# A change to a kernel

A Trainium2 kernel in Tile. Each change is traced through the code before it is run; then its result is given, and at the end why.

## The inputs

From the reference program:

~~~python
D_MODEL = 1024
BATCH = 1
SEQ = 128
DEPTH = 2
DEC_BATCH = 1
DEC_SEQ = 512
PAST_LEN = 256
GRID_W = 64
EPS = 1e-6
H_RET = 4
DK_RET = 64
DV_RET = 128
RET_W = H_RET * DV_RET
RET_CHUNK = 64
H_MLA = 8
Q_LORA = 384
KV_LORA = 256
D_NOPE = 64
D_ROPE = 32
D_VMLA = 64
MLA_W = H_MLA * D_VMLA
ROPE_BASE = 10000.0
Q_BLOCK = 128
F_GROUPS = 4
F_GROUP_W = 128
FOURIER_W = F_GROUPS * F_GROUP_W
N_BRANCH = 3
BRANCH_W = 512
SPLITS = [H_RET * DK_RET, H_RET * DK_RET, RET_W, RET_W,
          Q_LORA, KV_LORA, D_ROPE, MLA_W,
          FOURIER_W, FOURIER_W,
          N_BRANCH * D_MODEL]
IN_W = 256 + 256 + 512 + 512 + 384 + 256 + 32 + 512 + 512 + 512 + 3 * D_MODEL
kernel_name = "hybrid_diffusion_retention_mla_fourier_step"
_drawn_inputs = setup_inputs
def setup_inputs(seed: int = 0) -> dict:
    key = jax.random.key(seed)
    ks = jax.random.split(key, 20)
    f32 = jnp.float32
    nrm = lambda k, shape, s: jax.random.normal(k, shape, f32) * s
    gam = 1.0 - 2.0 ** (-5.0 - jnp.arange(H_RET, dtype=f32))
    logit = jnp.log(gam) - jnp.log1p(-gam)
    return {
        "x_prompt": nrm(ks[0], (BATCH, SEQ, D_MODEL), 1.0),
        "x_sample": nrm(ks[1], (DEC_BATCH, DEC_SEQ, D_MODEL), 1.0),
        "cache_ckv": nrm(ks[2], (DEC_BATCH, DEPTH, PAST_LEN, KV_LORA), 1.0),
        "cache_krope": nrm(ks[3], (DEC_BATCH, DEPTH, PAST_LEN, D_ROPE), 1.0),
        "state_ret": nrm(ks[4], (DEC_BATCH, DEPTH, 2, H_RET, DK_RET, DV_RET), 0.5),
        "c": nrm(ks[5], (DEC_BATCH, D_MODEL), 1.0),
        "c_ctx": nrm(ks[6], (D_MODEL,), 1.0),
        "norm_g": 1.0 + nrm(ks[7], (DEPTH, D_MODEL), 0.02),
        "w_mod": nrm(ks[8], (DEPTH, D_MODEL, 3 * D_MODEL), 0.3 * D_MODEL ** -0.5),
        "b_mod": nrm(ks[9], (DEPTH, 3 * D_MODEL), 0.01),
        "w_in": nrm(ks[10], (DEPTH, D_MODEL, IN_W), D_MODEL ** -0.5),
        "ret_decay_logit": logit[None, None, :] + nrm(ks[11], (DEPTH, 2, H_RET), 0.05),
        "q_norm_g": 1.0 + nrm(ks[12], (DEPTH, Q_LORA), 0.02),
        "w_q_up": nrm(ks[13], (DEPTH, Q_LORA, H_MLA * (D_NOPE + D_ROPE)), Q_LORA ** -0.5),
        "kv_norm_g": 1.0 + nrm(ks[14], (DEPTH, KV_LORA), 0.02),
        "w_kv_up": nrm(ks[15], (DEPTH, KV_LORA, H_MLA * (D_NOPE + D_VMLA)), KV_LORA ** -0.5),
        "w_branch": nrm(ks[16], (DEPTH, N_BRANCH, BRANCH_W, D_MODEL), BRANCH_W ** -0.5),
        "w_out": nrm(ks[17], (DEPTH, D_MODEL, D_MODEL), D_MODEL ** -0.5),
        "final_norm_g": 1.0 + nrm(ks[18], (D_MODEL,), 0.02),
    }
def setup_inputs(seed=0):
    import zlib
    import numpy as np
    out = dict(_drawn_inputs(seed))
    spreads = {}
    factors = {'cache_ckv': 8.0,
     'cache_krope': 8.0,
     'state_ret': 4.03,
     'q_norm_g': 8.0,
     'w_q_up': 5.618,
     'kv_norm_g': 2.993,
     'w_kv_up': 3.063,
     'final_norm_g': 2.898}
    for name, (base, spread) in spreads.items():
        noise = np.random.default_rng([zlib.crc32(name.encode()), seed]).standard_normal(out[name].shape)
        drawn = base * np.exp(spread * noise) if base else spread * noise
        out[name] = __import__('jax').numpy.asarray(drawn.astype(out[name].dtype))
    for name, factor in factors.items():
        out[name] = (out[name] * factor).astype(out[name].dtype)
    return out
~~~

## The kernel

This version passes the check below. Parts that the changes do not touch are left out, as marked.

~~~python
import numpy as np
from contextlib import ExitStack
import concourse.bass as bass
import concourse.tile as tile
from concourse import mybir
from concourse.masks import make_identity
F32 = mybir.dt.float32
F32R = mybir.dt.float32r
AF = mybir.ActivationFunctionType
ALU = mybir.AluOpType
AX = mybir.AxisListType
P = 128
D = 1024
NK = 8
T = 512
TP = 128
TT = 640
NT = 5
DEPTH = 2
EPS = 1e-6
PAST = 256
KEYS = PAST + TT
C_RQ, C_RK, C_RV, C_RZ, C_LAT = 0, 256, 512, 1024, 1536
C_MZ, C_FU, C_FZ, C_GL = 2208, 2720, 3232, 3744
SCALE = 96.0 ** -0.5
def build(nc, tc, A, O):
    PE, ACT, DVE, POOL = nc.tensor, nc.scalar, nc.vector, nc.gpsimd
    root = ExitStack()
    def pool(stack, name, bufs=1, **kw):
        return stack.enter_context(tc.tile_pool(name=name, bufs=bufs, reuse_waits="tile", **kw))
# ... lines 31 to 42 stand in the diff
        return sb.rearrange("p (h n) -> p h n", h=2)
    def split(hi, lo, src, scale=None, heng=None, leng=None):
        (heng or ACT)
        if scale is None:
            if heng is DVE or heng is POOL:
                heng.tensor_copy(hi, src)
            else:
                ACT.copy(hi, src)
            (leng or DVE).tensor_tensor(lo, src, hi.bitcast(F32), op=ALU.subtract)
        else:
            ACT.mul(hi, src, scale)
            DVE.scalar_tensor_tensor(lo, src, scale, hi.bitcast(F32), op0=ALU.mult, op1=ALU.subtract)
    def mm3(out, ah, al, bh, bl, first, last):
        PE.matmul(out, ah, bh, start=first, stop=False)
        PE.matmul(out, ah, bl, start=False, stop=False)
        PE.matmul(out, al, bh, start=False, stop=last)
    def wraw(view, a, n):
        raw = wp.tile([P, 1024], F32, name="raw", tag="raw", bufs=2)
        rv = raw[:, : a * n].rearrange("p (a n) -> p a n", a=a)
        nc.sync.dma_start(rv, view)
        return rv
    def wtiles(a, n):
        hi = wp.tile([P, 1024], F32R, name="wh", tag="wh", bufs=4)
        lo = wp.tile([P, 1024], F32R, name="wl", tag="wl", bufs=4)
        return (hi[:, : a * n].rearrange("p (a n) -> p a n", a=a),
                lo[:, : a * n].rearrange("p (a n) -> p a n", a=a))
    def wload(view, a, n):
        rv = wraw(view, a, n)
        hi, lo = wtiles(a, n)
        split(hi, lo, rv, leng=POOL)
        return hi, lo
    def rows(w, k0, nk, c0, n):
        return w[k0 * P:(k0 + nk) * P, c0:c0 + n].rearrange("(k p) n -> p k n", p=P)
    ident = cp.tile([P, P], F32, name="ident")
# ... lines 77 to 79 left out
    mhalf = cp.tile([P, 16], F32, name="mhalf")
# ... lines 81 to 95 left out
    lg = cp.tile([P, 16], F32, name="lg")
# ... lines 97 to 106 left out
    ACT.activation(cth, cT, AF.Tanh, scale=0.5)
    DVE.scalar_tensor_tensor(cth, cth, 1.0, cT, op0=ALU.add, op1=ALU.mult)
# ... lines 109 to 112 left out
    ACT.activation(ey, ab, AF.Exp, scale=-1.0)
    DVE.tensor_scalar(ab, ey, 2.0, None, op0=ALU.add)
    DVE.reciprocal(ab, ab)
    DVE.tensor_tensor(ey, ey, ab, op=ALU.mult)
    DVE.tensor_tensor(ab, ey, ey, op=ALU.mult)
    pl = cp.tile([P, 16], F32, name="pl")
    DVE.memset(pl, 1.0 / 19.0)
    for n in (17, 15, 13, 11, 9, 7, 5, 3, 1):
        DVE.tensor_tensor(pl, pl, ab, op=ALU.mult)
        DVE.tensor_scalar(pl, pl, 1.0 / n, None, op0=ALU.add)
# ... lines 123 to 131 stand in the diff
    ACT.activation(dec, dec, AF.Exp)
    modT = [cp.tile([P, 24, 2], F32, name=f"modT{l}") for l in range(DEPTH)]
    def mod(l, b, mp_, nk=2, bufs=2):
        ps = sm()
        for j in range(NK // nk):
            rv = mp_.tile([P, nk, 512], F32, name="mraw", tag="mraw", bufs=bufs)
            nc.sync.dma_start(rv, A["w_mod"][l].rearrange("(p k) n -> p k n", k=NK)[:, nk * j:nk * j + nk, 512 * b:512 * b + 512])
            for i in range(nk):
                k = nk * j + i
# ... lines 141 to 147 stand in the diff
            PE.matmul(po[:, 2 * j:2 * j + 2], mp[:, j * P:(j + 1) * P], sel, start=True, stop=True)
        bt = vT[:, 16 + 24 * l + 4 * b:20 + 24 * l + 4 * b]
        DVE.tensor_tensor(modT[l][:, 4 * b:4 * b + 4, :], po[:, 0:8].rearrange("p (n c) -> p n c", c=2),
                          bt.unsqueeze(2).to_broadcast([P, 4, 2]), op=ALU.add)
        if b in (2, 3):
            n0 = 4 * (b - 2)
# ... lines 154 to 156 left out
    hh = [hp.tile([P, TT], F32R, name=f"hh{k}") for k in range(NK)]
    hl = [hp.tile([P, TT], F32R, name=f"hl{k}") for k in range(NK)]
    om = [hp.tile([P, TT], F32, name=f"om{w}") for w in range(4)]
    xd = [[dp.tile([P, TT], F32, name=f"xd{l}_{d}") for d in range(NK)] for l in range(DEPTH)]
    def rms_bcast(tp, xts):
        S = tp.tile([P, TT], F32, name="nS", tag="nS", bufs=1)
# ... lines 163 to 169 left out
        ps = sm()
# ... lines 171 to 181 left out
    def make_h(l, tp, xts):
        R = rms_bcast(tp, xts)
        for d in range(NK):
            u = tp.tile([P, TT], F32, name="nu", tag="ntmp", bufs=2)
            for c, s in ((0, slice(0, T)), (1, slice(T, TT))):
                DVE.scalar_tensor_tensor(u[:, s], xts[d][:, s], modT[l][:, 8 + d, c:c + 1], R[:, s],
                                         op0=ALU.mult, op1=ALU.mult)
                bias = modT[l][:, d, c:c + 1]
# ... lines 190 to 192 left out
    PASSES = ((0, 0), (0, 1), (1, 0))
    def gemmT(ps, ws, xs, nk, first=True, last=True):
# ... lines 195 to 199 left out
    def inT(l, c0):
        w = wload(rows(A["w_in"][l], 0, NK, c0, P), NK, P)
        ps = big()
        gemmT(ps, w, (hh, hl), NK)
        return ps
    def inN(l, c0):
        ws = [wload(rows(A["w_in"][l], 4 * i, 4, c0, 256), 4, 256) for i in range(2)]
        for t in range(NT):
            ps = sm()
            ts_ = slice(t * P, (t + 1) * P)
            for k in range(NK):
# ... lines 211 to 221 stand in the diff
        for hf in range(2):
            c0 = C_LAT + 336 * hf
            pa = big()
            acc = [sm()[:, 0:336], sm()[:, 0:336], sm()[:, 0:336], pa[:, 0:336], pa[:, 512:848]]
            for k0, nk in ((0, 3), (3, 3), (6, 2)):
                wh, wl = wload(rows(A["w_in"][l], k0, nk, c0, 336), nk, 336)
# ... lines 228 to 240 left out
        DVE.tensor_scalar(ss[:, 1, :], ss[:, 1, :], 1.0 / 256, EPS, op0=ALU.mult, op1=ALU.add)
        POOL.tensor_tensor(ss, ss, mhalf[:, 0:10].rearrange("p (a b) -> p a b", a=2), op=ALU.pow)
        DVE.tensor_scalar(ss[:, 0, :], ss[:, 0, :], SCALE, None, op0=ALU.mult)
        gkv = ap.tile([P, 256], F32, name="gkv")
        nc.sync.dma_start(gkv, A["kv_norm_g"][l].partition_broadcast(P))
        ckh = ap.tile([P, 2, KEYS], F32R, name="ckh")
        ckl = ap.tile([P, 2, KEYS], F32R, name="ckl")
        kth = [ap.tile([96, KEYS], F32R, name=f"kth{i}") for i in range(3)]
# ... lines 249 to 255 stand in the diff
                nc.sync.dma_start(cn, A["cache_ckv"][0, l, kt * P:(kt + 1) * P, :])
                nc.sync.dma_start(kr[:, 64:96], A["cache_krope"][0, l, kt * P:(kt + 1) * P, :])
            else:
                t = kt - 2
                DVE.scalar_tensor_tensor(cn, lat[t][:, 384:640], ss[:, 1, t:t + 1], gkv, op0=ALU.mult, op1=ALU.mult)
                src = lat[t][:, 640:672]
# ... lines 262 to 276 left out
        for k in range(3):
            rv = wraw(A["w_q_up"][l, k * P:(k + 1) * P, :].unsqueeze(1), 1, 768)
            hi, lo = wtiles(1, 768)
# ... lines 280 to 302 left out
        wkv = []
        for k in range(2):
            rv = wraw(A["w_kv_up"][l, k * P:(k + 1) * P, :].unsqueeze(1), 1, 1024)
            hi, lo = wtiles(1, 1024)
            s = rv.rearrange("p a (h two e) -> p (a two) h e", two=2, e=64)
            hv = hi.rearrange("p a (two h e) -> p (a two) h e", two=2, e=64)
            lv = lo.rearrange("p a (two h e) -> p (a two) h e", two=2, e=64)
# ... lines 310 to 392 stand in the diff
        DVE.tensor_tensor(out, po[0:64, :n], tmp[:, :n], op=ALU.add)
    def softmax(ap, Sv, n, total):
        nm = ap.tile([P, 1], F32, name="nm", tag="nm", bufs=3)
        DVE.tensor_reduce(nm, Sv, axis=AX.XY if len(Sv.shape) == 3 else AX.X, op=ALU.max, negate=True)
        pt = ap.tile([P, 768], F32, name="pt", tag="pt", bufs=2)
        pv = h2(pt) if len(Sv.shape) == 3 else pt[:, :n]
        ACT.activation(pv, Sv, AF.Exp, bias=nm, accum_out=total)
        return pt
# ... lines 401 to 408 stand in the diff
                o = 16 * r + 8 * two
                i = 16 * r + 8 * (1 - two)
# ... lines 411 to 423 stand in the diff
        s0h = rp.tile([P, 4, P], F32R, name="s0h")
        s0l = rp.tile([P, 4, P], F32R, name="s0l")
        split(s0h, s0l, s0)
        vh = [rp.tile([P, 512], F32R, name=f"vh{t}") for t in range(NT)]
        vl = [rp.tile([P, 512], F32R, name=f"vl{t}") for t in range(NT)]
# ... lines 429 to 446 stand in the diff
            DVE.tensor_copy(kn, ps[:, :P])
            kw = rp.tile([P, 2, 2, 64], F32, name="kw", tag="kw", bufs=1)
            for e in range(2):
                for d in range(2):
                    DVE.tensor_scalar(kw[:, e, d, :], kn[:, 64 * e:64 * e + 64], dec[:, l, d, 2 * pr + e:2 * pr + e + 1],
                                      None, op0=ALU.mult)
            kwh = rp.tile([P, 2, P], F32R, name="kwh", tag="kwh", bufs=1)
            kwl = rp.tile([P, 2, P], F32R, name="kwl", tag="kwl", bufs=1)
# ... lines 455 to 538 stand in the diff
            un = [None] * 4
            for t, ps in inN(l, C_FU + 256 * ch):
                if t < 4:
                    un[t] = fp.tile([P, 256], F32, name=f"un{t}", tag=f"un{t}", bufs=2)
                    ACT.copy(un[t], ps)
                else:
# ... lines 545 to 551 stand in the diff
                    DVE.tensor_tensor(f, un[s], un[s + 2], op=op)
# ... lines 553 to 559 stand in the diff
                U = sm()
# ... lines 561 to 567 stand in the diff
                uh = fp.tile([P, 512], F32R, name="uh", tag="uh", bufs=2)
                ul = fp.tile([P, 512], F32R, name="ul", tag="ul", bufs=2)
                split(uh, ul, U, scale=1.0 / 256)
                V = big()
                Cs, Ss = (cf[0][:, 0, 0:P], cf[1][:, 0, 0:P]), (cf[0][:, 0, P:256], cf[1][:, 0, P:256])
                mm3(V[:, 0:256], Cs[0], Cs[1], uh[:, 0:256], ul[:, 0:256], True, True)
                mm3(V[:, 512:768], Ss[0], Ss[1], uh[:, 256:512], ul[:, 256:512], True, True)
# ... lines 575 to 585 left out
                Up = sm()
                mm3(Up[:, :256], uph[:, gs], upl[:, gs], tp_[0][:, 0, :], tp_[1][:, 0, :], True, True)
                split(upc[0][:, g, :], upc[1][:, g, :], Up[:, 0:P], scale=1.0 / 128)
                split(ups[0][:, g, :], ups[1][:, g, :], Up[:, P:256], scale=-1.0 / 128)
        Vp = sm()
        fl2 = lambda a: a.rearrange("p g n -> p (g n)")
        mm3(Vp, cf[0][:, 0, 0:P], cf[1][:, 0, 0:P], fl2(upc[0]), fl2(upc[1]), True, False)
# ... lines 593 to 598 stand in the diff
        for t in range(NT):
            PE.transpose(ps[:, t * P:(t + 1) * P], xn[t][:, d * P:(d + 1) * P], ident)
        xt = prep.tile([P, TT], F32, name=f"xt{d}")
        DVE.tensor_copy(xt, ps[:, :TT])
        nc.scalar.dma_start(xd[0][d], xt)
        xts.append(xt)
# ... lines 605 to 608 left out
    for l in range(DEPTH):
        with ExitStack() as s:
            attention(l, pool(s, f"at{l}"))
        s2 = ExitStack()
        rp2 = pool(s2, f"res{l}")
# ... lines 614 to 638 stand in the diff
                    if l == 1 and n == 0 and d in (2, 6):
                        mod(1, 4 + d // 4, gp)
# ... lines 641 to 647 stand in the diff
                    gemmT(ps, (wb[0][:, :, o:o + P], wb[1][:, :, o:o + P]), (brh, brl), 4)
                    if n == 0:
# ... lines 650 to 662 stand in the diff
                fj = xp.tile([P, P], F32, name="fj")
                yf = xp.tile([P, NT, D], F32, name="yf")
# ... lines 665 to 671 stand in the diff
                gemmT(ps, w, (mh, ml), NK)
                xt = (orr + off)[d]
                for c, a, b, o in ((0, 0, 320, 0), (0, 320, 512, 512), (1, 512, 640, 704)):
                    DVE.scalar_tensor_tensor(xt[:, a:b], ps[:, o:o + b - a], modT[l][:, 16 + d, c:c + 1], xo[:, a:b],
                                             op0=ALU.mult, op1=ALU.add)
                if l + 1 < DEPTH:
                    nc.scalar.dma_start(xd[l + 1][d], xt)
                else:
                    for t in range(NT):
                        pt = sm()
# ... lines 682 to 702 left out
def _constants():
    k = {}
    p = np.arange(128)
    sel = np.zeros((128, 2), np.float32)
    for j in range(4):
        for c in range(2):
            sel[32 * j + c, c] = 1.0
    k["k_sel"] = sel
# ... lines 711 to 717 stand in the diff
    cos, sin = [], []
    for pos in (i // 64, i % 64):
        ang = (pos.astype(f32)[:, None] * inv[None, :]).astype(np.float64)
        cos += [np.cos(ang), np.cos(ang)]
        sin += [-np.sin(ang), np.sin(ang)]
    k["k_rope"] = np.concatenate(cos + sin, 1).astype(f32)
    s = np.arange(256)[:, None]
    te = 2 * np.arange(128)[None, :]
# ... lines 726 to 734 left out
def _pack(inputs):
    arrays = {n: np.ascontiguousarray(a) for n, a in inputs.items()}
    rows = [arrays[n].reshape(-1, 128) for n in ("norm_g", "b_mod", "final_norm_g", "q_norm_g")]
# ... lines 738 to 740 left out
_OUTS = [("y_prompt", (1, 128, 1024)), ("y_sample", (1, 512, 1024)), ("new_ckv", (1, 2, 128, 256)),
         ("new_krope", (1, 2, 128, 32)), ("new_ret", (1, 2, 2, 4, 64, 128))]
def kernel(**inputs):
# ... lines 744 to 748 left out
    A = {n[3:]: nc.dram_tensor(n, a.shape, mybir.dt.from_np(a.dtype), kind="ExternalInput").ap()
         for n, a in arrays.items()}
    O = {n: nc.dram_tensor("out_" + n, s, F32, kind="ExternalOutput").ap() for n, s in _OUTS}
# ... lines 752 to 755 left out
~~~

## The check

Each version is built for the chip and then run in the instruction-level simulator with its race detector on. The run must end, and the outputs must be finite and agree with the reference within bounds. A version can fail by a data race, a semaphore race, a deadlock, NaN or inf, wrong values, a read of memory that it has not written, or a refusal by the build. The simulator fills memory that was never written with NaN and refuses most reads of bytes that still belong to an earlier tile. Tile gives a tile its slot at its first write; tiles of one tag take their slots in the order in which the code first writes them, while other ready work may be reordered; a deadlock over slots is found when the kernel is built.

## Change 1, to the kernel above

~~~diff
--- before.py
+++ after.py
@@ -31,12 +31,15 @@
     cp = pool(root, "cp")
     hp = pool(root, "hp")
     wp = pool(root, "wp", 4)
+    fl = pool(root, "fl", 2)
     pp = pool(root, "pp", 2, space=bass.MemoryType.PSUM)
     dp = pool(root, "dp", 1, space=bass.MemoryType.DRAM)
     def big():
         return pp.tile([P, 1024], F32, name="big", tag="big", bufs=2)
     def sm():
-        return pp.tile([P, 512], F32, name="sm", tag="sm", bufs=4)
+        return pp.tile([P, 512], F32, name="sm", tag="sm", bufs=3)
+    def fillp():
+        return pp.tile([P, 512], F32, name="fill", tag="fill", bufs=1)
     def halves(ps):
         return ps.rearrange("p (h n) -> p h n", h=2)[:, :, :320]
     def h2(sb):
@@ -123,9 +126,10 @@
     DVE.scalar_tensor_tensor(pl, pl, -2.0, ey, op0=ALU.mult, op1=ALU.mult)
     DVE.scalar_tensor_tensor(lg, lg, 0.0, pl, op0=ALU.min, op1=ALU.add)
     lgv = lg.rearrange("p (l d h) -> p l d h", l=2, d=2)
-    lgc = cp.tile([P, 2, 4], F32, name="lgc")
-    DVE.tensor_copy(lgc[0:64], lgv[0:64, :, 0, :])
-    DVE.tensor_copy(lgc[64:128], lgv[64:128, :, 1, :])
+    lgc = cp.tile([P, 2, 2, 2], F32, name="lgc")
+    lgp = lg.rearrange("p (l d h e) -> p l d h e", l=2, d=2, e=2)
+    for e in range(2):
+        DVE.tensor_copy(lgc[64 * e:64 * e + 64], lgp[64 * e:64 * e + 64, :, :, :, e])
     dec = cp.tile([P, 2, 2, 4], F32, name="dec")
     for d in range(2):
         DVE.tensor_scalar(dec[:, :, d, :], lgv[:, :, d, :], expo[:, d:d + 1], None, op0=ALU.mult)
@@ -141,7 +145,7 @@
                 g = 32 * (k % 4)
                 PE.matmul(ps[g:g + 32, :], cs[:, k, :], rv[:, i, :], start=(k < 4), stop=(k >= 4),
                           tile_position=(0, g))
-        mp = mp_.tile([P, 512], F32, name="mp", tag="mp", bufs=1)
+        mp = fl.tile([P, 512], F32, name="mp", tag="th", bufs=2)
         ACT.copy(mp, ps)
         po = sm()
         for j in range(4):
@@ -211,11 +215,16 @@
                 wh, wl = ws[k // 4]
                 mm3(ps[:, :256], hh[k][:, ts_], hl[k][:, ts_], wh[:, k % 4, :], wl[:, k % 4, :], k == 0, k == NK - 1)
             yield t, ps[:, :256]
-    def silu2(tp, l, c0):
-        z = halves(inT(l, c0))
-        th = tp.tile([P, TT], F32, name="th", tag="th", bufs=2)
-        ACT.activation(h2(th), z, AF.Tanh, scale=0.5)
-        DVE.scalar_tensor_tensor(h2(th), h2(th), 1.0, z, op0=ALU.add, op1=ALU.mult)
+    def silu2(l, c0):
+        w = wload(rows(A["w_in"][l], 0, NK, c0, P), NK, P)
+        th = fl.tile([P, TT], F32, name="th", tag="th", bufs=2)
+        for h in range(2):
+            ps = fillp()[:, :320]
+            hs = slice(320 * h, 320 * h + 320)
+            for k in range(NK):
+                mm3(ps, w[0][:, k, :], w[1][:, k, :], hh[k][:, hs], hl[k][:, hs], k == 0, k == NK - 1)
+            ACT.activation(th[:, hs], ps, AF.Tanh, scale=0.5)
+            DVE.scalar_tensor_tensor(th[:, hs], th[:, hs], 1.0, ps, op0=ALU.add, op1=ALU.mult)
         return th
     def attention(l, ap):
         lat = [ap.tile([P, 768], F32, name=f"lat{t}", tag="qn", bufs=5) for t in range(NT)]
@@ -249,7 +258,7 @@
         ktl = [ap.tile([96, KEYS], F32R, name=f"ktl{i}") for i in range(3)]
         krp = big()
         for kt in range(7):
-            cn = ap.tile([P, 256], F32, name="cn", tag="cn", bufs=2)
+            cn = ap.tile([P, 256], F32, name="cn", tag="ft", bufs=2)
             kr = ap.tile([P, 96], F32, name="kr", tag="kr", bufs=2)
             POOL.memset(kr[:, 0:64], 0.0)
             if kt < 2:
@@ -310,83 +319,117 @@
             split(hv, lv, s)
             wkv.append((hi[:, 0, :], lo[:, 0, :]))
         rsum = ap.tile([P, NT, 8], F32, name="rsum")
-        vt = [None] * 7
-        for hd in range(8):
-            if hd % 4 == 0:
-                for kt in range(7):
-                    ps = sm()
-                    for k in range(2):
-                        cs_ = slice(512 + 64 * hd, 512 + 64 * hd + 256)
-                        mm3(ps[:, :256], ckh[:, k, kt * P:(kt + 1) * P], ckl[:, k, kt * P:(kt + 1) * P],
-                            wkv[k][0][:, cs_], wkv[k][1][:, cs_], k == 0, k == 1)
-                    vt[kt] = ap.tile([P, 4, P], F32R, name=f"vt{kt}", tag=f"vt{kt}", bufs=1)
-                    split(vt[kt][:, :, 0:64], vt[kt][:, :, 64:128], ps[:, :256].rearrange("p (h e) -> p h e", h=4))
-            if hd % 2 == 0:
-                ps = big()
+        vt = [[None] * 7 for _ in range(2)]
+        qT = [None] * 8
+        pts = {}
+        def values(g):
+            for kt in range(7):
+                ps = sm()
                 for k in range(2):
-                    for i, (a, b) in enumerate(PASSES):
-                        for h in range(2):
-                            PE.matmul(ps[:, 512 * h:512 * h + 448], wkv[k][a][:, 64 * hd:64 * hd + 128],
-                                      (ckh, ckl)[b][:, k, 448 * h:448 * h + 448],
-                                      start=(k == 0 and i == 0), stop=(k == 1 and i == 2))
-                pv = ps.rearrange("p (h n) -> p h n", h=2)[:, :, :448]
-                for e in range(2):
-                    s = (hd + e) % 3
-                    split(h2(kth[s][0:64, :]), h2(ktl[s][0:64, :]), pv[64 * e:64 * e + 64])
-            kh, kl = kth[hd % 3], ktl[hd % 3]
+                    cs_ = slice(512 + 256 * g, 768 + 256 * g)
+                    mm3(ps[:, :256], ckh[:, k, kt * P:(kt + 1) * P], ckl[:, k, kt * P:(kt + 1) * P],
+                        wkv[k][0][:, cs_], wkv[k][1][:, cs_], k == 0, k == 1)
+                v = ap.tile([P, 4, P], F32R, name=f"vt{kt}", tag=f"vt{kt}", bufs=1)
+                split(v[:, :, 0:64], v[:, :, 64:128], ps[:, :256].rearrange("p (h e) -> p h e", h=4))
+                vt[g][kt] = v
+        def keys(hd):
+            ps = big()
+            for k in range(2):
+                for i, (a, b) in enumerate(PASSES):
+                    for h in range(2):
+                        PE.matmul(ps[:, 512 * h:512 * h + 448], wkv[k][a][:, 64 * hd:64 * hd + 128],
+                                  (ckh, ckl)[b][:, k, 448 * h:448 * h + 448],
+                                  start=(k == 0 and i == 0), stop=(k == 1 and i == 2))
+            pv = ps.rearrange("p (h n) -> p h n", h=2)[:, :, :448]
+            for e in range(2):
+                s = (hd + e) % 3
+                split(h2(kth[s][0:64, :]), h2(ktl[s][0:64, :]), pv[64 * e:64 * e + 64])
+        def queries(hd):
             ps = big()
             for t in range(NT):
                 PE.transpose(ps[0:96, t * P:(t + 1) * P], qn[t][:, 96 * hd:96 * hd + 96], ident)
             qh = ap.tile([96, TT], F32R, name="qh", tag="qh", bufs=2)
             ql = ap.tile([96, TT], F32R, name="ql", tag="ql", bufs=2)
             split(qh, ql, ps[0:96, :TT])
+            qT[hd] = (qh, ql)
+        def scores(hd, t):
+            S = big()
+            for i, (a, b) in enumerate(PASSES):
+                for h in range(2):
+                    PE.matmul(S[:, 512 * h:512 * h + 384], qT[hd][a][:, t * P:(t + 1) * P],
+                              (kth, ktl)[b][hd % 3][:, 384 * h:384 * h + 384], start=(i == 0), stop=(i == 2))
+            return softmax(ap, S.rearrange("p (h n) -> p h n", h=2)[:, :, :384], 768, rsum[:, t, hd:hd + 1])
+        def turn(hd, t, pt):
+            if t % 2 == 0:
+                pts[hd, t // 2] = tuple([ap.tile([P, 3, 256], F32R, name=f"{n}{i}", tag=n, bufs=4) for i in range(2)]
+                                        for n in ("pth", "ptl"))
+            pth, ptl = pts[hd, t // 2]
+            for i in range(2):
+                tp_ = sm()
+                for c in range(3):
+                    kt = 3 * i + c
+                    PE.transpose(tp_[:, c * P:(c + 1) * P], pt[:, kt * P:(kt + 1) * P], ident)
+                qs_ = slice((t % 2) * P, (t % 2) * P + P)
+                split(pth[i][:, :, qs_], ptl[i][:, :, qs_], tp_[:, 0:384].rearrange("p (c n) -> p c n", c=3))
+        def mix(hd, qb):
+            po = sm()
+            for kt in range(6):
+                for b in range(2):
+                    PE.matmul(po[:, :256], vt[hd // 4][kt][:, hd % 4, :], pts[hd, qb][b][kt // 3][:, kt % 3, :],
+                              start=(kt == 0 and b == 0), stop=(kt == 5 and b == 1))
             orow = slice(64 * (hd % 2), 64 * (hd % 2) + 64)
-            for qb in range(2):
-                pth = [ap.tile([P, 3, 256], F32R, name=f"pth{i}", tag="pth", bufs=4) for i in range(2)]
-                ptl = [ap.tile([P, 3, 256], F32R, name=f"ptl{i}", tag="ptl", bufs=4) for i in range(2)]
-                for qi in range(2):
-                    qs_ = slice((2 * qb + qi) * P, (2 * qb + qi + 1) * P)
-                    S = big()
-                    for i, (a, b) in enumerate(PASSES):
-                        for h in range(2):
-                            PE.matmul(S[:, 512 * h:512 * h + 384], (qh, ql)[a][:, qs_],
-                                      (kh, kl)[b][:, 384 * h:384 * h + 384], start=(i == 0), stop=(i == 2))
-                    Sv = S.rearrange("p (h n) -> p h n", h=2)[:, :, :384]
-                    pt = softmax(ap, Sv, 768, rsum[:, 2 * qb + qi, hd:hd + 1])
-                    for i in range(2):
-                        tp_ = sm()
-                        for c in range(3):
-                            kt = 3 * i + c
-                            PE.transpose(tp_[:, c * P:(c + 1) * P], pt[:, kt * P:(kt + 1) * P], ident)
-                        split(pth[i][:, :, qi * P:(qi + 1) * P], ptl[i][:, :, qi * P:(qi + 1) * P],
-                              tp_[:, 0:384].rearrange("p (c n) -> p c n", c=3))
-                po = sm()
-                for kt in range(6):
-                    for b in range(2):
-                        PE.matmul(po[:, :256], vt[kt][:, hd % 4, :], (pth, ptl)[b][kt // 3][:, kt % 3, :],
-                                  start=(kt == 0 and b == 0), stop=(kt == 5 and b == 1))
-                fold(ap, om[hd // 2][orow, 256 * qb:256 * qb + 256], po, 256)
+            fold(ap, om[hd // 2][orow, 256 * qb:256 * qb + 256], po, 256)
+        def prompt(hd):
+            qh, ql = qT[hd]
             S = sm()
             for i, (a, b) in enumerate(PASSES):
-                PE.matmul(S[:, :P], (qh, ql)[a][:, T:TT], (kh, kl)[b][:, 768:896], start=(i == 0), stop=(i == 2))
+                PE.matmul(S[:, :P], (qh, ql)[a][:, T:TT], (kth, ktl)[b][hd % 3][:, 768:896], start=(i == 0), stop=(i == 2))
             pt = softmax(ap, S[:, :P], P, rsum[:, 4, hd:hd + 1])
             tp_ = sm()
             PE.transpose(tp_[:, :P], pt[:, :P], ident)
-            pph = ap.tile([P, P], F32R, name="pph", tag="pph", bufs=1)
-            ppl = ap.tile([P, P], F32R, name="ppl", tag="ppl", bufs=1)
+            pph = ap.tile([P, P], F32R, name="pph", tag="kr", bufs=2)
+            ppl = ap.tile([P, P], F32R, name="ppl", tag="kr", bufs=2)
             split(pph, ppl, tp_[:, :P])
             po = sm()
             for b in range(2):
-                PE.matmul(po[:, :P], vt[6][:, hd % 4, :], (pph, ppl)[b], start=(b == 0), stop=(b == 1))
-            fold(ap, om[hd // 2][orow, T:TT], po, P)
-            if hd % 2 == 1:
-                DVE.reciprocal(rsum[:, :, hd - 1:hd + 1], rsum[:, :, hd - 1:hd + 1])
-                rb = ap.tile([P, NT, 2, 64], F32, name="rb2", tag="pt", bufs=2)
-                POOL.tensor_copy(rb, rsum[:, :, hd - 1:hd + 1].unsqueeze(3).to_broadcast([P, NT, 2, 64]))
-                ps = big()
-                for t in range(NT):
-                    PE.transpose(ps[:, t * P:(t + 1) * P], rb[:, t].rearrange("p h n -> p (h n)"), ident)
-                DVE.tensor_tensor(om[hd // 2], om[hd // 2], ps[:, :TT], op=ALU.mult)
+                PE.matmul(po[:, :P], vt[hd // 4][6][:, hd % 4, :], (pph, ppl)[b], start=(b == 0), stop=(b == 1))
+            fold(ap, om[hd // 2][64 * (hd % 2):64 * (hd % 2) + 64, T:TT], po, P)
+        def gate(w):
+            rs_ = rsum[:, :, 2 * w:2 * w + 2]
+            DVE.reciprocal(rs_, rs_)
+            rb = ap.tile([P, NT, 2, 64], F32, name="rb2", tag="pt", bufs=2)
+            POOL.tensor_copy(rb, rs_.unsqueeze(3).to_broadcast([P, NT, 2, 64]))
+            ps = big()
+            for t in range(NT):
+                PE.transpose(ps[:, t * P:(t + 1) * P], rb[:, t].rearrange("p h n -> p (h n)"), ident)
+            DVE.tensor_tensor(om[w], om[w], ps[:, :TT], op=ALU.mult)
+            z = silu2(l, C_MZ + P * w)
+            DVE.scalar_tensor_tensor(om[w], om[w], 0.5, z, op0=ALU.mult, op1=ALU.mult)
+        queries(0)
+        keys(0)
+        values(0)
+        prev = None
+        for hd in range(8):
+            for t in range(4):
+                pt = scores(hd, t)
+                if prev is not None:
+                    turn(*prev)
+                    if prev[1] % 2 == 1:
+                        mix(prev[0], prev[1] // 2)
+                prev = (hd, t, pt)
+                if t == 1 and hd < 7:
+                    queries(hd + 1)
+                    if hd % 2 == 1:
+                        keys(hd + 1)
+                if t == 3:
+                    prompt(hd)
+                    if hd == 3:
+                        values(1)
+            if hd % 2 == 1 and hd > 1:
+                gate(hd // 2 - 1)
+        turn(*prev)
+        mix(prev[0], 1)
+        gate(3)
     def fold(ap, out, po, n):
         tmp = ap.tile([64, 256], F32, name="ft", tag="ft", bufs=2)
         ACT.copy(tmp[:, :n], po[64:128, :n])
@@ -401,8 +444,8 @@
     def rot(ap, out, src, t, nh):
         cosv = rope[:, t, 0:32].unsqueeze(1).to_broadcast([P, nh, 32])
         sinv = rope[:, t, 32:64].rearrange("p (r two f) -> p r two f", r=2, two=2)
-        a = ap.tile([P, 8, 32], F32, name="ra", tag="ra", bufs=1)
-        b = ap.tile([P, 8, 32], F32, name="rb", tag="rb", bufs=1)
+        a = ap.tile([P, 8, 32], F32, name="ra", tag="pt", bufs=2)
+        b = ap.tile([P, 8, 32], F32, name="rb", tag="pt", bufs=2)
         POOL.tensor_tensor(a[:, :nh], src, cosv, op=ALU.mult)
         for r in range(2):
             for two in range(2):
@@ -411,13 +454,13 @@
                 POOL.tensor_tensor(b[:, :nh, o:o + 8], src[:, :, i:i + 8],
                                    sinv[:, r, two].unsqueeze(1).to_broadcast([P, nh, 8]), op=ALU.mult)
         POOL.tensor_tensor(out, a[:, :nh], b[:, :nh], op=ALU.add)
-    def retention(l, rp, orr):
+    def retention(l, rp, orr, spare):
         dpos = rp.tile([P, 896], F32, name="dpos")
         dneg = rp.tile([P, 896], F32, name="dneg")
         nc.sync.dma_start(dpos, A["k_delta"][0])
         nc.sync.dma_start(dneg, A["k_delta"][1])
-        pos = rp.tile([P, T], F32, name="pos")
-        nc.sync.dma_start(pos, A["k_pos"])
+        pos = rp.tile([P, 2, T], F32, name="pos")
+        nc.sync.dma_start(pos, A["k_pos"].partition_broadcast(P))
         s0 = rp.tile([P, 4, P], F32, name="s0", tag="pf", bufs=2)
         for d in range(2):
             nc.sync.dma_start(s0[64 * d:64 * d + 64], A["state_ret"][0, l, d].rearrange("h k v -> k h v"))
@@ -429,18 +472,28 @@
         def values(g):
             for t, ps in inN(l, C_RV + 256 * g):
                 split(vh[t][:, 256 * g:256 * g + 256], vl[t][:, 256 * g:256 * g + 256], ps)
-        for pr in range(2):
-            psq = inT(l, C_RQ + P * pr)
+        pair = [None] * 2
+        head = {}
+        outp = {}
+        def load_pair(pr):
+            ps = inT(l, C_RQ + P * pr)
+            qf = spare[pr]
+            ACT.copy(h2(qf), halves(ps))
             qh = rp.tile([P, TT], F32R, name="rqh", tag="rqh", bufs=2)
             ql = rp.tile([P, TT], F32R, name="rql", tag="rql", bufs=2)
-            split(h2(qh), h2(ql), halves(psq))
-            psk = inT(l, C_RK + P * pr)
+            split(qh, ql, qf)
+            ps = inT(l, C_RK + P * pr)
             kh = rp.tile([P, TT], F32R, name="rkh", tag="rkh", bufs=2)
             kl = rp.tile([P, TT], F32R, name="rkl", tag="rkl", bufs=2)
-            split(h2(kh), h2(kl), halves(psk), scale=0.125)
+            split(h2(kh), h2(kl), halves(ps), scale=0.125)
             kp = rp.tile([P, P], F32, name="kp", tag="kp", bufs=1)
-            ACT.mul(kp, psk[:, 704:832], 0.125)
-            values(pr)
+            ACT.mul(kp, ps[:, 704:832], 0.125)
+            E = rp.tile([P, 2, T], F32, name="E", tag="E", bufs=1)
+            for d in range(2):
+                ACT.activation(E[:, d, :], pos[:, d, :], AF.Exp, scale=lgc[:, l, d, pr:pr + 1])
+            pair[pr] = (qf, qh, ql, kh, kl, kp, E)
+        def states(pr):
+            kp = pair[pr][5]
             ps = sm()
             PE.transpose(ps[:, :P], kp, ident)
             kn = rp.tile([P, P], F32, name="kn", tag="kp", bufs=1)
@@ -455,84 +508,109 @@
             split(kwh, kwl, kw.rearrange("p e d k -> p e (d k)"))
             for e in range(2):
                 hd = 2 * pr + e
-                r0 = 64 * e
-                rs = slice(r0, r0 + 64)
                 vs = slice(P * hd, P * hd + P)
                 ps = sm()
                 mm3(ps[:, :P], kwh[:, e, :], kwl[:, e, :], vh[4][:, vs], vl[4][:, vs], True, True)
-                st = rp.tile([P, P], F32, name="st", tag="st", bufs=2)
+                st = rp.tile([P, P], F32, name="st", tag="st", bufs=1)
                 ACT.copy(st, ps[:, :P])
                 for d in range(2):
-                    nc.scalar.dma_start(O["new_ret"][0, l, d, hd], st[64 * d:64 * d + 64, :])
-                strip = rp.tile([P, 896], F32, name="strip", tag="strip", bufs=1)
-                i0 = 8 * l + hd
-                DVE.tensor_scalar(strip, dpos, lg[:, i0:i0 + 1], None, op0=ALU.mult)
-                DVE.scalar_tensor_tensor(strip, dneg, lg[:, i0 + 4:i0 + 5], strip, op0=ALU.mult, op1=ALU.add)
-                ACT.activation(strip, strip, AF.Exp)
-                POOL.tensor_tensor(strip[:, 384:512], strip[:, 384:512], ident, op=ALU.add)
-                E = rp.tile([P, T], F32, name="E", tag="E", bufs=1)
-                ACT.activation(E, pos, AF.Exp, scale=lgc[:, l, hd:hd + 1])
-                qf = rp.tile([P, T], F32, name="qf", tag="qf", bufs=1)
-                for d in range(2):
-                    ds_ = slice(64 * d, 64 * d + 64)
-                    for c0, c1, o in ((0, 320, 0), (320, 512, 512)):
-                        DVE.tensor_tensor(qf[ds_, c0:c1], psq[rs, o:o + c1 - c0], E[ds_, c0:c1], op=ALU.mult)
-                qsh = rp.tile([P, T], F32R, name="qsh", tag="qsh", bufs=1)
-                qsl = rp.tile([P, T], F32R, name="qsl", tag="qsl", bufs=1)
-                split(qsh, qsl, qf)
-                po = big()
-                mm3(po[:, :T], s0h[:, hd, :], s0l[:, hd, :], qsh, qsl, True, False)
-                for jt in range(4):
-                    js = slice(jt * P, (jt + 1) * P)
-                    S = sm()
-                    mm3(S, kh[rs, js], kl[rs, js], qh[rs, 0:T], ql[rs, 0:T], True, True)
-                    pf = rp.tile([P, T], F32, name="pf", tag="pf", bufs=2)
-                    DVE.tensor_tensor(pf, S, strip[:, 384 - P * jt:896 - P * jt], op=ALU.mult)
-                    ph = rp.tile([P, T], F32R, name="ph", tag="ph", bufs=2)
-                    pl_ = rp.tile([P, T], F32R, name="pl_", tag="pl_", bufs=2)
-                    split(ph, pl_, pf)
-                    mm3(po[:, :T], vh[jt][:, vs], vl[jt][:, vs], ph, pl_, False, jt == 3)
-                S = sm()
-                mm3(S[:, :P], kh[rs, T:TT], kl[rs, T:TT], qh[rs, T:TT], ql[rs, T:TT], True, True)
-                pf = rp.tile([P, T], F32, name="pf", tag="pf", bufs=2)
-                DVE.tensor_tensor(pf[:, :P], S[:, :P], strip[:, 384:512], op=ALU.mult)
-                ph = rp.tile([P, T], F32R, name="ph", tag="ph", bufs=2)
-                pl_ = rp.tile([P, T], F32R, name="pl_", tag="pl_", bufs=2)
-                split(ph[:, :P], pl_[:, :P], pf[:, :P])
-                mm3(po[:, T:TT], vh[4][:, vs], vl[4][:, vs], ph[:, :P], pl_[:, :P], True, True)
-                of = rp.tile([P, TT], F32, name="of", tag="of", bufs=1)
-                ACT.copy(of, po[:, :TT])
-                pn = big()
-                st6 = rp.tile([P, NT, 6], F32, name="st6", tag="st6", bufs=1)
-                mv = rp.tile([P, NT, 2], F32, name="mv", tag="mv", bufs=1)
-                for t in range(NT):
-                    PE.transpose(pn[:, t * P:(t + 1) * P], of[:, t * P:(t + 1) * P], ident)
-                for t in range(NT):
-                    DVE.bn_stats(st6[:, t, :], pn[:, t * P:(t + 1) * P])
-                    DVE.bn_aggr(mv[:, t, :], st6[:, t, :])
-                rs5 = rp.tile([P, NT], F32, name="rs5", tag="rs5", bufs=1)
-                nm5 = rp.tile([P, NT], F32, name="nm5", tag="nm5", bufs=1)
-                POOL.tensor_scalar(rs5, mv[:, :, 1], EPS, None, op0=ALU.add)
-                POOL.tensor_tensor(rs5, rs5, mhalf[:, 0:NT], op=ALU.pow)
-                DVE.scalar_tensor_tensor(nm5, mv[:, :, 0], -1.0, rs5, op0=ALU.mult, op1=ALU.mult)
-                nn = rp.tile([P, TT], F32, name="nn", tag="of", bufs=1)
-                for t in range(NT):
-                    ACT.activation(nn[:, t * P:(t + 1) * P], pn[:, t * P:(t + 1) * P], AF.Identity,
-                                   bias=nm5[:, t:t + 1], scale=rs5[:, t:t + 1])
-                pt = big()
-                for t in range(NT):
-                    PE.transpose(pt[:, t * P:(t + 1) * P], nn[:, t * P:(t + 1) * P], ident)
-                ACT.copy(orr[hd], pt[:, :TT])
+                    nc.sync.dma_start(O["new_ret"][0, l, d, hd], st[64 * d:64 * d + 64, :])
+        def prepare(hd):
+            strip = rp.tile([P, 896], F32, name="strip", tag="strip", bufs=2)
+            i0 = 8 * l + hd
+            DVE.tensor_scalar(strip, dpos, lg[:, i0:i0 + 1], None, op0=ALU.mult)
+            DVE.scalar_tensor_tensor(strip, dneg, lg[:, i0 + 4:i0 + 5], strip, op0=ALU.mult, op1=ALU.add)
+            ACT.activation(strip, strip, AF.Exp)
+            POOL.tensor_tensor(strip[:, 384:512], strip[:, 384:512], ident, op=ALU.add)
+            qf, E = pair[hd // 2][0], pair[hd // 2][6]
+            rs = slice(64 * (hd % 2), 64 * (hd % 2) + 64)
+            qd = rp.tile([P, T], F32, name="qd", tag="pf", bufs=2)
+            for d in range(2):
+                DVE.tensor_tensor(qd[64 * d:64 * d + 64], qf[rs, :T], E[rs, d, :], op=ALU.mult)
+            qsh = rp.tile([P, T], F32R, name="qsh", tag="qsh", bufs=1)
+            qsl = rp.tile([P, T], F32R, name="qsl", tag="qsl", bufs=1)
+            split(qsh, qsl, qd)
+            head[hd] = (strip, qsh, qsl)
+        def score(hd, jt):
+            _, qh, ql, kh, kl, _, _ = pair[hd // 2]
+            strip = head[hd][0]
+            rs = slice(64 * (hd % 2), 64 * (hd % 2) + 64)
+            js = slice(jt * P, (jt + 1) * P)
+            c0, n, m0 = (0, T, 384 - P * jt) if jt < 4 else (T, P, 384)
+            S = sm()
+            mm3(S[:, :n], kh[rs, js], kl[rs, js], qh[rs, c0:c0 + n], ql[rs, c0:c0 + n], True, True)
+            pf = rp.tile([P, T], F32, name="pf", tag="pf", bufs=2)
+            DVE.tensor_tensor(pf[:, :n], S[:, :n], strip[:, m0:m0 + n], op=ALU.mult)
+            ph = rp.tile([P, T], F32R, name="ph", tag="ph", bufs=2)
+            pl_ = rp.tile([P, T], F32R, name="pl_", tag="pl_", bufs=2)
+            split(ph[:, :n], pl_[:, :n], pf[:, :n])
+            return ph[:, :n], pl_[:, :n]
+        def mix(hd, jt, p):
+            vs = slice(P * hd, P * hd + P)
+            if jt == 0:
+                outp[hd] = big()
+            po = outp[hd]
+            if jt < 4:
+                mm3(po[:, :T], vh[jt][:, vs], vl[jt][:, vs], p[0], p[1], jt == 0, False)
+            else:
+                mm3(po[:, T:TT], vh[4][:, vs], vl[4][:, vs], p[0], p[1], True, True)
+            if jt == 3:
+                mm3(po[:, :T], s0h[:, hd, :], s0l[:, hd, :], head[hd][1], head[hd][2], False, True)
+        def norm(hd):
+            of = rp.tile([P, TT], F32, name="of", tag="of", bufs=1)
+            ACT.copy(of, outp[hd][:, :TT])
+            pn = big()
+            st6 = rp.tile([P, NT, 6], F32, name="st6", tag="st6", bufs=1)
+            mv = rp.tile([P, NT, 2], F32, name="mv", tag="mv", bufs=1)
+            for t in range(NT):
+                PE.transpose(pn[:, t * P:(t + 1) * P], of[:, t * P:(t + 1) * P], ident)
+            for t in range(NT):
+                DVE.bn_stats(st6[:, t, :], pn[:, t * P:(t + 1) * P])
+                DVE.bn_aggr(mv[:, t, :], st6[:, t, :])
+            rs5 = rp.tile([P, NT], F32, name="rs5", tag="rs5", bufs=1)
+            nm5 = rp.tile([P, NT], F32, name="nm5", tag="nm5", bufs=1)
+            POOL.tensor_scalar(rs5, mv[:, :, 1], EPS, None, op0=ALU.add)
+            POOL.tensor_tensor(rs5, rs5, mhalf[:, 0:NT], op=ALU.pow)
+            DVE.scalar_tensor_tensor(nm5, mv[:, :, 0], -1.0, rs5, op0=ALU.mult, op1=ALU.mult)
+            nn = rp.tile([P, TT], F32, name="nn", tag="of", bufs=1)
+            for t in range(NT):
+                ACT.activation(nn[:, t * P:(t + 1) * P], pn[:, t * P:(t + 1) * P], AF.Identity,
+                               bias=nm5[:, t:t + 1], scale=rs5[:, t:t + 1])
+            z = silu2(l, C_RZ + P * hd)
+            pt = big()
+            for t in range(NT):
+                PE.transpose(pt[:, t * P:(t + 1) * P], nn[:, t * P:(t + 1) * P], ident)
+            DVE.scalar_tensor_tensor(orr[hd], pt[:, :TT], 0.5, z, op0=ALU.mult, op1=ALU.mult)
+        load_pair(0)
+        prepare(0)
+        values(0)
+        prev = None
+        for hd in range(4):
+            for jt in range(5):
+                p = score(hd, jt)
+                if prev is not None:
+                    mix(*prev)
+                prev = (hd, jt, p)
+                if jt == 1 and hd == 0:
+                    states(0)
+                    load_pair(1)
+                    values(1)
+                if jt == 1 and hd == 2:
+                    states(1)
+                if jt == 2 and hd < 3:
+                    prepare(hd + 1)
+                if jt == 1 and hd > 0:
+                    norm(hd - 1)
+        mix(*prev)
+        norm(3)
     def fourier(l, fp, of):
         def table(name, src, a, n):
-            raw = wraw(src, a, n)
+            raw = fp.tile([P, a, n], F32, name="traw", tag="traw", bufs=2)
+            nc.sync.dma_start(raw, src)
             hi = fp.tile([P, a, n], F32R, name=name + "h")
             lo = fp.tile([P, a, n], F32R, name=name + "l")
-            split(hi, lo, raw)
+            split(hi, lo, raw, leng=POOL)
             return hi, lo
-        teo = [table(f"te{i}", A["k_dft"][i].rearrange("(a p) n -> p a n", p=P), 2, 256) for i in range(2)]
-        tp_ = table("tpr", A["k_dftp"].unsqueeze(1), 1, 256)
-        cf = table("tcf", A["k_dftf"].unsqueeze(1), 1, 256)
         upc = [fp.tile([P, 4, P], F32R, name=f"upc{i}") for i in range(2)]
         ups = [fp.tile([P, 4, P], F32R, name=f"ups{i}") for i in range(2)]
         for ch in range(2):
@@ -545,7 +623,11 @@
                     uph = fp.tile([P, 256], F32R, name="uph", tag="uph", bufs=2)
                     upl = fp.tile([P, 256], F32R, name="upl", tag="upl", bufs=2)
                     split(uph, upl, ps)
-            fl = []
+            if ch == 0:
+                teo = [table(f"te{i}", A["k_dft"][i].rearrange("(a p) n -> p a n", p=P), 2, 256) for i in range(2)]
+                tp_ = table("tpr", A["k_dftp"].unsqueeze(1), 1, 256)
+                cf = table("tcf", A["k_dftf"].unsqueeze(1), 1, 256)
+            fd = []
             for i, op in ((0, ALU.add), (1, ALU.subtract)):
                 for s in range(2):
                     f = fp.tile([P, 256], F32, name="ff", tag="ff", bufs=2)
@@ -553,7 +635,7 @@
                     fh = fp.tile([P, 256], F32R, name=f"fh{i}{s}", tag=f"fh{i}{s}", bufs=2)
                     fw = fp.tile([P, 256], F32R, name=f"fw{i}{s}", tag=f"fw{i}{s}", bufs=2)
                     split(fh, fw, f)
-                    fl.append((fh, fw))
+                    fd.append((fh, fw))
             for gg in range(2):
                 g = 2 * ch + gg
                 gs = slice(gg * P, (gg + 1) * P)
@@ -561,7 +643,7 @@
                 Uv = U.rearrange("p (a e n) -> p e a n", a=2, e=2)
                 for i in range(2):
                     for s in range(2):
-                        fh, fw = fl[2 * i + s]
+                        fh, fw = fd[2 * i + s]
                         mm3(Uv[:, i], fh[:, gs], fw[:, gs],
                             teo[i][0][:, s, :].rearrange("p (a n) -> p a n", a=2),
                             teo[i][1][:, s, :].rearrange("p (a n) -> p a n", a=2), s == 0, s == 1)
@@ -593,6 +675,8 @@
         mm3(Vp, cf[0][:, 0, P:256], cf[1][:, 0, P:256], fl2(ups[0]), fl2(ups[1]), False, True)
         for g in range(4):
             DVE.tensor_copy(of[g][:, T:TT], Vp[:, g * P:(g + 1) * P])
+            z = silu2(l, C_FZ + P * g)
+            DVE.scalar_tensor_tensor(of[g], of[g], 0.5, z, op0=ALU.mult, op1=ALU.mult)
     xts = []
     for d in range(NK):
         ps = big()
@@ -614,25 +698,21 @@
         orr = [rp2.tile([P, TT], F32, name=f"or{w}") for w in range(4)]
         off = [rp2.tile([P, TT], F32, name=f"of{w}") for w in range(4)]
         with ExitStack() as s:
-            retention(l, pool(s, f"re{l}"), orr)
+            retention(l, pool(s, f"re{l}"), orr, off)
         with ExitStack() as s:
             fourier(l, pool(s, f"fo{l}"), off)
         s3 = ExitStack()
         mgp = pool(s3, f"mg{l}")
         mg = [mgp.tile([P, TT], F32, name=f"mg{d}") for d in range(NK)]
+        mh = [mgp.tile([P, TT], F32R, name=f"mh{d}") for d in range(NK)]
+        ml = [mgp.tile([P, TT], F32R, name=f"ml{d}") for d in range(NK)]
         with ExitStack() as s:
             gp = pool(s, f"ga{l}")
-            for n, (idx, src, cz) in enumerate(((1, om, C_MZ), (0, orr, C_RZ), (2, off, C_FZ))):
-                brh, brl = [], []
+            for n, (idx, src) in enumerate(((1, om), (0, orr), (2, off))):
+                brh = [gp.tile([P, TT], F32R, name=f"bh{w}", tag=f"bh{w}", bufs=1) for w in range(4)]
+                brl = [gp.tile([P, TT], F32R, name=f"bl{w}", tag=f"bl{w}", bufs=1) for w in range(4)]
                 for w in range(4):
-                    z = silu2(gp, l, cz + P * w)
-                    b = gp.tile([P, TT], F32, name="bf", tag="bf", bufs=2)
-                    DVE.scalar_tensor_tensor(b, src[w], 0.5, z, op0=ALU.mult, op1=ALU.mult)
-                    bh = gp.tile([P, TT], F32R, name=f"bh{w}", tag=f"bh{w}", bufs=1)
-                    bl = gp.tile([P, TT], F32R, name=f"bl{w}", tag=f"bl{w}", bufs=1)
-                    split(bh, bl, b)
-                    brh.append(bh)
-                    brl.append(bl)
+                    split(brh[w], brl[w], src[w])
                 for d in range(NK):
                     if l == 0 and d in (2, 6):
                         mod(*((0, 4), (0, 5), (1, 2), (1, 0), (1, 3), (1, 1))[2 * n + d // 4], gp)
@@ -641,7 +721,7 @@
                     if d % 2 == 0:
                         wb = wload(rows(A["w_branch"][l, idx], 0, 4, P * d, 256), 4, 256)
                     gl = halves(inT(l, C_GL + D * idx + P * d))
-                    th = gp.tile([P, TT], F32, name="tg", tag="tg", bufs=2)
+                    th = fl.tile([P, TT], F32, name="tg", tag="th", bufs=2)
                     ACT.activation(h2(th), gl, AF.Tanh, scale=0.5)
                     ps = big()
                     o = P * (d % 2)
@@ -650,13 +730,11 @@
                         DVE.scalar_tensor_tensor(h2(mg[d]), h2(th), 1.0, halves(ps), op0=ALU.add, op1=ALU.mult)
                     else:
                         DVE.scalar_tensor_tensor(h2(th), h2(th), 1.0, halves(ps), op0=ALU.add, op1=ALU.mult)
-                        POOL.tensor_tensor(mg[d], mg[d], th, op=ALU.add)
+                        (DVE if n == 2 else POOL).tensor_tensor(mg[d], mg[d], th, op=ALU.add)
+                    if n == 2:
+                        split(mh[d], ml[d], mg[d], scale=0.5)
         with ExitStack() as s:
             xp = pool(s, f"xo{l}")
-            mh = [xp.tile([P, TT], F32R, name=f"mh{d}") for d in range(NK)]
-            ml = [xp.tile([P, TT], F32R, name=f"ml{d}") for d in range(NK)]
-            for d in range(NK):
-                split(mh[d], ml[d], mg[d], scale=0.5)
             xts = []
             if l + 1 == DEPTH:
                 fsq = xp.tile([P, NT, NK], F32, name="fsq")
@@ -665,7 +743,7 @@
                 fg = xp.tile([P, D], F32, name="fg")
                 nc.sync.dma_start(fg, A["final_norm_g"].partition_broadcast(P))
             for d in range(NK):
-                xo = xp.tile([P, TT], F32, name="xo", tag="xo", bufs=2)
+                xo = om[d % 4]
                 nc.sync.dma_start(xo, xd[l][d])
                 w = wload(rows(A["w_out"][l], 0, NK, P * d, P), NK, P)
                 ps = big()
@@ -711,7 +789,7 @@
     delta = (np.arange(896)[None, :] - 384 - p[:, None]).astype(np.float32)
     k["k_delta"] = np.stack([np.maximum(delta, 0), np.maximum(-delta, 0)])
     i = np.arange(512)
-    k["k_pos"] = np.concatenate([np.tile(i + 1, (64, 1)), np.tile(512 - i, (64, 1))]).astype(np.float32)
+    k["k_pos"] = np.stack([i + 1, 512 - i]).astype(np.float32)
     k["k_expo"] = np.stack([127 - p, p], 1).astype(np.float32)
     f32 = np.float32
     inv = np.power(f32(10000.0), -(np.arange(8, dtype=f32) / f32(8)), dtype=f32)
~~~

### Trace

1. The diff in order.
 - Pools: new SBUF pool `fl`; tag "sm" falls from 4 to 3 buffers; new PSUM tag "fill", one buffer.
 - `lgc` becomes [P,2,2,2], indexed by partition half e.
 - `mp` moves to `fl` tag "th".
 - `silu2` works in two 320-column halves through `fillp()`.
 - `cn` takes tag "ft"; `ra` and `rb` take "pt"; `pph` and `ppl` take "kr".
 - Attention is cut into `values`, `keys`, `queries`, `scores`, `turn`, `mix`, `prompt` and `gate`, with `prev` lagging one step. `vt{kt}` keeps `bufs=1`.
 - Retention is cut the same way: `pos` [P,2,T], `E` with `bufs=1`, `qf` in `spare`.
 - Fourier tables get tag "traw" and load later; gating moves into each branch.
 - `mh` and `ml` move to `mgp`; `xo` reuses `om`; `k_pos` becomes [2,512].

2. PSUM space. "big" is 4096 bytes times 2, so 4 banks; "sm" is 3 banks; "fill" is 1 bank. The total is 8 banks of 2 KiB, which the Trainium skill's PSUM page gives as the whole of it. It fits exactly.

3. Does the lat loop need more than three "sm" slots? `acc` holds three `sm()` and one `big()` split at column 512, so three slots hold its partial sums. The printed `wload` uses no PSUM. The drain of these accumulators is in left-out lines. The three slots cover the three live ones.

4. `lgc`: for e=0, partitions 0-63 receive heads 2·pr, for e=1 partitions 64-127 receive heads 2·pr+1, both indexed [l,d,pr]. `E[:, d, :]` uses `lgc[:, l, d, pr:pr+1]`, a [P,1] scale. In `prepare`, `rs` selects the half of head hd and d the direction. `pos[:, 0]` is i+1 and `pos[:, 1]` is 512−i, as the two halves of the old constant were. The values agree.

5. `silu2`: each half holds 320 columns in one bank, 24 matmuls, start at k=0 and stop at k=7. `fillp()` is taken twice with one slot. The second half first writes after the ACT and DVE reads of the first half, which stand earlier in the code. There is no cycle. The DVE operation has one PSUM input.

6. `kth` and `ktl` are three fixed buffers. At hd=1, t=1, `keys(2)` writes buffers 2 and 0. Head 1 uses buffer 1, and head 0's last reader, `prompt(0)`, stands earlier. At hd=3, `keys(4)` writes 1 and 2 while head 3 uses 0. At hd=5, `keys(6)` writes 0 and 1 while head 5 uses 2. This holds.

7. "pt", two slots. At t, `scores` writes a new tile while the previous one awaits `turn`. At t=3, `prompt` takes the slot that `turn(hd, 2)` has freed, and its tile is read at once. `gate` then takes `rb2` while `pt(hd,3)` is live, and is finished before `scores(hd+1, 0)`. Two slots suffice. `rb2` is 2560 bytes against 3072.

8. "pth" and "ptl", four slots each, take two tiles per pair of t. The pair for head hd, qb=1 is made in `turn(hd, 2)`. The pair two earlier has been read by its `mix` by then. "qh" has two slots: `queries(hd+1)` replaces head hd−1, whose `prompt` is past.

9. `vt{kt}` has one slot per kt. `values(0)` fills group 0. Is group 0 finished when `values(1)` is called? By hand at hd=3:
 - t=2: `scores(3,2)`, `turn(3,1)`, `mix(3,0)`.
 - t=3: `scores(3,3)`, `turn(3,2)`; `prev[1]` is 2, so no mix; `prev = (3, 3, pt)`; `prompt(3)`; then `values(1)`.
 - `gate(0)`.
 - hd=4, t=0: `scores(4,0)`, `turn(3,3)`, `mix(3,1)`.
 So `mix(3,1)`, which reads `vt[hd // 4][kt]` with hd//4 = 0 for kt 0 to 5, is written after `values(1)`. Python keeps both groups in separate lists, so it names the old tiles.

10. What does that ask of the slots? The first write of group 1's `vt0` is the `split` in `values(1)`. It must wait until group 0's `vt0` is released, and the release depends on all its readers, `mix(3,1)` included. May `mix(3,1)` be reordered ahead? It needs `turn(3,3)` for the second half of `pts[3,1]`, and both draw tiles of tag "sm".

11. Count "sm" over `values(1)`. Each kt takes one `sm()`, written by matmuls and freed only after both reads of `split`. The first of these writes v:
 - kt=0: sm slot held, `split` waits for `vt0`.
 - kt=1: second slot, waits for `vt1`.
 - kt=2: third slot, waits for `vt2`.
 - kt=3: needs a fourth; `bufs=3`.
 Tiles of one tag are first written in code order, so the `tp_` of `turn(3,3)` comes behind the tiles of kt=3 to kt=6. None can get a slot. The cycle is `mix(3,1)` → `turn(3,3)` transpose → an sm slot → `split` of kt=0 → slot of `vt0` → `mix(3,1)`. Reordering other work cannot break it. Only `vt6` would be free, since its last reader is `prompt(3)`, and it stands last.

12. Did the removed code have this hazard? There `vt` was refilled at `hd % 4 == 0`, after both qb blocks and the prompt of head 3, so every reader preceded the refill. The one-step lag of `prev` creates the crossing.

13. Retention has a similar crossing. `load_pair(1)` at hd=0, jt=1 writes a new `E` (`bufs=1`), while `prepare(1)` at jt=2 still reads `pair[0][6]`. `E` of pair 1 waits for `prepare(1)`. The nearby work between them does not read the new `E`, so a reorder might serve this one; it is a weaker case and comes later.

14. `mix` in retention starts at jt=0 and ends with the state matmul after jt=3; the prompt part uses columns 512 to 639, another bank. `head[hd]` is still held then, since `prepare(hd+1)` writes `qsh` (`bufs=1`) at jt=2, before `mix(hd,3)` at jt=4. That is another wait on a later reader: `split(qsh, ...)` of head 1 waits for `mix(0,3)`, which needs later scores through "pf", where `qd` already holds one of two slots. The other slot can still carry one score at a time, up to the next code-order limits, so it is less certain than step 11.

15. Other moves: `xo = om[d % 4]` is written after the branch reads of `om`, and its reuse is tracked on the same tile. `mh` and `ml` are written at n=2 from the completed `mg`. Neither is met before attention.

16. Weighing: the slot cycle at `values(1)` in layer 0 is certain on every order that the tag rule permits, and is found when the kernel is built, before any data flows. The crossings in retention lie behind it. The forecast is a deadlock over `vt0` and the "sm" slots.

Verdict before the run: it deadlocks (chance of passing: 3 in 100).

### Result

The version deadlocked.

~~~text
DeadlockException: Deadlock detected!
Tile vt0_1855 (needed by I-1856, InstTensorCopy from kernel.py::53) is waiting for a slot of tag 'vt0' (without tag= or offset=, a tile's tag is its name) of pool 'at0' (bufs=1); all of that tag's slots are held by vt0_1131.
Tile vt1_1865 (needed by I-1866, InstTensorCopy from kernel.py::53) is waiting for a slot of tag 'vt1' (without tag= or offset=, a tile's tag is its name) of pool 'at0' (bufs=1); all of that tag's slots are held by vt1_1141.
Tile sm_1878 (needed by I-1879, InstMatmult from kernel.py::59) is waiting for a slot of tag 'sm' (without tag= or offset=, a tile's tag is its name) of pool 'pp' (bufs=3); all of that tag's slots are held by sm_1848, sm_1858, sm_1868.
Tile vt2_1875 (needed by I-1876, InstTensorCopy from kernel.py::53) is waiting for a slot of tag 'vt2' (without tag= or offset=, a tile's tag is its name) of pool 'at0' (bufs=1); all of that tag's slots are held by vt2_1151.
Tile pt_2038 (needed by I-2039, InstActivation from kernel.py::442) is waiting for a slot of tag 'pt' (without tag= or offset=, a tile's tag is its name) of pool 'at0' (bufs=2); all of that tag's slots are held by pt_1810, pt_1999.
Tile big_2105 (needed by I-2106, InstMatmult from kernel.py::359) is waiting for a slot of tag 'big' (without tag= or offset=, a tile's tag is its name) of pool 'pp' (bufs=2); all of that tag's slots are held by big_2029, big_2066.
Tile wh_2989 (needed by I-2991, InstTensorCopy from kernel.py::53) is waiting for a slot of tag 'wh' (without tag= or offset=, a tile's tag is its name) of pool 'wp' (bufs=4); all of that tag's slots are held by wh_1086, wh_1092, wh_2829, wh_2929.
Tile raw_3069 (needed by I-3070, InstDMACopy from kernel.py::65) is waiting for a slot of tag 'raw' (without tag= or offset=, a tile's tag is its name) of pool 'wp' (bufs=2); all of that tag's slots are held by raw_2987, raw_3063.
[cut]
~~~

## Trying a fix

Steps 9 to 11 found this fault: `vt0_1855`, `vt1_1865` and `vt2_1875` wait for group 0's tiles, while `sm_1848`, `sm_1858` and `sm_1868` fill tag "sm" and `sm_1878` waits. A repair must put `values(1)` behind `mix(3, 1)`; that needs no extra buffers.

~~~diff
--- before.py
+++ after.py
@@ -422,8 +422,8 @@
                     if hd % 2 == 1:
                         keys(hd + 1)
+                if t == 0 and hd == 4:
+                    values(1)
                 if t == 3:
                     prompt(hd)
-                    if hd == 3:
-                        values(1)
             if hd % 2 == 1 and hd > 1:
                 gate(hd // 2 - 1)
~~~

At hd=4, t=0, `mix(3, 1)` now precedes the refill, and group 1's first reader, `mix(4, 0)`, comes at t=2. The retention waits on `E` and `qsh` also cross code order, but the second "pf" slot lets scores reach `mix(0, 3)`, so they should resolve. The main risk is code the deadlock hid, and SBUF space, which left-out lines keep from being totalled; a pass is likelier than not. Chance of passing: 77 in 100.

The patched version passed the check.

The run confirms the cause and that the `E` and `qsh` waits resolve; the patched version was not run on a chip. The patch cures the fault for the check. In the code it gives up placing the group 1 value matmuls ahead of `gate(0)` and `scores(4, 0)`; the lag and the rest of the change stay. By the slots alone the word "must" in the try is too strong: `bufs=2` on `vt{kt}`, at 14336 more bytes per partition, would also let group 1 be written while `mix(3, 1)` still needs group 0, but only if SBUF had room for them. That was not run, and the left-out lines keep its SBUF space from being totalled.

## Why change 1 failed

The deciding rule, that tiles of one tag are first written in code order, comes from the check's description: a refill that waits for a late reader must not hold slots which that reader's own inputs still need. Before the change, the refill at `hd % 4 == 0` stood after every reader of the old group, so no such wait could close into a cycle.

On a chip. The build stops while the instructions are being ordered, so no program exists and nothing reaches a chip.

The trace in hindsight. The forecast was right, and steps 9 to 11 decided it. Step 3 rested partly on left-out lines about draining `acc`. Steps 13 and 14 left doubts over `E` and `qsh` in retention; the patched version has both orders unchanged and builds, so neither is a deadlock there. Step 12 names correctly what protected the old kernel.

To carry over. When a change moves a reader or a refill, list for each tag, whatever its `bufs`, the last reader of the tile whose slot the refill takes, and check whether it stands before the refill in the code. If it does not, check whether that reader, or the work that feeds it, itself waits on the refill, needs a slot of a tag that the refill, or work that waits on the refill, can exhaust, or first writes a tile that stands in the code behind one of the same tag which work that waits on the refill first writes.
